# A change to a kernel

A Trainium2 kernel in Tile. Each change is traced through the code before it is run; then its result is given, and at the end why.

## The inputs

From the reference program:

~~~python
D_MODEL = 2048
BATCH = 1
SEQ = 256
DEPTH = 1
GRID_W = 64
N_MEM = 256
NA_HEADS = 8
NA_HEAD_DIM = 128
NA_MAX_ROWS = 8
NA_COLS = 16
RET_HEADS = 8
RET_QK_DIM = 128
RET_V_DIM = 256
RET_CHUNK = 128
ROPE_BASE = 10000.0
XA_HEADS = 4
XA_HEAD_DIM = 256
D_FF = 4 * D_MODEL
N_BRANCH = 3
EPS = 1e-6
NA_W = NA_HEADS * NA_HEAD_DIM
RET_QK_W = RET_HEADS * RET_QK_DIM
RET_V_W = RET_HEADS * RET_V_DIM
XA_W = XA_HEADS * XA_HEAD_DIM
IN_SPLITS = (NA_W, NA_W, NA_W, RET_QK_W, RET_QK_W, RET_V_W, RET_V_W, XA_W, D_MODEL, D_MODEL, D_MODEL)
D_IN = sum(IN_SPLITS)
kernel_name = 'hybrid_na_retention_memxattn_encoder'
_drawn_inputs = setup_inputs
def setup_inputs(seed: int = 0) -> dict:
    key = jax.random.key(seed)
    ks = jax.random.split(key, 24)
    f32 = jnp.float32
    def nrm(k, shape, scale):
        return jax.random.normal(k, shape, f32) * scale
    def gain(k, shape):
        return 1.0 + 0.02 * jax.random.normal(k, shape, f32)
    e = 5.0 + np.arange(RET_HEADS, dtype=np.float32)
    base_logit = jnp.asarray(np.log(np.power(2.0, e) - 1.0).astype(np.float32))
    return {
        'x': nrm(ks[0], (BATCH, SEQ, D_MODEL), 1.0),
        'mem': nrm(ks[1], (BATCH, N_MEM, D_MODEL), 1.0),
        'norm_mix_g': gain(ks[2], (DEPTH, D_MODEL)),
        'w_in': nrm(ks[3], (DEPTH, D_MODEL, D_IN), D_MODEL ** -0.5),
        'na_q_norm_g': gain(ks[4], (DEPTH, NA_HEAD_DIM)),
        'na_k_norm_g': gain(ks[5], (DEPTH, NA_HEAD_DIM)),
        'na_rpb': nrm(ks[6], (DEPTH, NA_HEADS, 2 * NA_MAX_ROWS - 1, 2 * NA_COLS - 1), 0.02),
        'ret_decay_logit_fwd': base_logit[None] + nrm(ks[7], (DEPTH, RET_HEADS), 0.01),
        'ret_decay_logit_bwd': base_logit[None] + nrm(ks[8], (DEPTH, RET_HEADS), 0.01),
        'ret_gn_g': gain(ks[9], (DEPTH, RET_V_W)),
        'mem_norm_g': gain(ks[10], (DEPTH, D_MODEL)),
        'w_mem_kv': nrm(ks[11], (DEPTH, D_MODEL, 2 * XA_W), D_MODEL ** -0.5),
        'xa_q_norm_g': gain(ks[12], (DEPTH, XA_HEAD_DIM)),
        'xa_k_norm_g': gain(ks[13], (DEPTH, XA_HEAD_DIM)),
        'w_br_na': nrm(ks[14], (DEPTH, NA_W, D_MODEL), NA_W ** -0.5),
        'w_br_ret': nrm(ks[15], (DEPTH, RET_V_W, D_MODEL), RET_V_W ** -0.5),
        'w_br_mem': nrm(ks[16], (DEPTH, XA_W, D_MODEL), XA_W ** -0.5),
        'w_out': nrm(ks[17], (DEPTH, D_MODEL, D_MODEL), D_MODEL ** -0.5),
        'norm_ffn_g': gain(ks[18], (DEPTH, D_MODEL)),
        'w_ff1': nrm(ks[19], (DEPTH, D_MODEL, D_FF), D_MODEL ** -0.5),
        'w_ff2': nrm(ks[20], (DEPTH, D_FF, D_MODEL), D_FF ** -0.5),
    }
def setup_inputs(seed=0):
    import zlib
    import numpy as np
    out = dict(_drawn_inputs(seed))
    spreads = {}
    factors = {'norm_mix_g': 3.82,
     'na_q_norm_g': 113.234,
     'na_k_norm_g': 35.403,
     'na_rpb': 200.0,
     'ret_gn_g': 22.584,
     'mem_norm_g': 21.984,
     'xa_q_norm_g': 21.981,
     'xa_k_norm_g': 8.0,
     'norm_ffn_g': 12.071}
    for name, (base, spread) in spreads.items():
        noise = np.random.default_rng([zlib.crc32(name.encode()), seed]).standard_normal(out[name].shape)
        drawn = base * np.exp(spread * noise) if base else spread * noise
        out[name] = __import__('jax').numpy.asarray(drawn.astype(out[name].dtype))
    for name, factor in factors.items():
        out[name] = (out[name] * factor).astype(out[name].dtype)
    return out
~~~

## The kernel

This version passes the check below. Parts that the changes do not touch are left out, as marked.

~~~python
import math
from contextlib import ExitStack
import numpy as np
from numpy.lib.stride_tricks import sliding_window_view
import concourse.bass as bass
import concourse.tile as tile
from concourse import mybir
from concourse.masks import make_identity
from concourse._compat import with_exitstack
F32 = mybir.dt.float32
F32R = mybir.dt.float32r
AF = mybir.ActivationFunctionType
ALU = mybir.AluOpType
AX = mybir.AxisListType
P = 128
D = 2048
S = 256
NT = S // P
KT = D // P
CW = 512
UK = 2
DFF = 4 * D
GRID_W = 64
NA_H, NA_D = 8, 128
RET_H, RET_QK, RET_V = 8, 128, 256
XA_H, XA_D = 4, 256
EPS = 1e-6
GAINS = [("g_mix", KT), ("g_ffn", KT), ("g_mem", KT), ("g_gn", KT), ("ret_logits", 2 * RET_H),
         ("gq", 1), ("gk", 1), ("gxq", 2), ("gxk", 2)]
TABLES = [("mask", S), ("cos", NT * 64), ("sin", NT * 64), ("dist_f", 3 * P), ("dist_b", 3 * P)]
class Task:
    def __init__(self, gen, after=()):
        self.gen = gen
        self.after = list(after)
        self.done = False
        self.want, self.not_before = None, 0
    def ready(self, now):
        return now >= self.not_before and all(a.done for a in self.after)
    def step(self, now):
        try:
            want = next(self.gen)
        except StopIteration:
            self.done = True
            return
        self.want, delay = want if want is not None else (None, 1)
        self.not_before = now + delay
@with_exitstack
def encoder_layer(ctx: ExitStack, tc: tile.TileContext, a, out):
    nc = tc.nc
    const = ctx.enter_context(tc.tile_pool(name="const", bufs=1))
    wp = ctx.enter_context(tc.tile_pool(name="wp", bufs=4))
    qp = ctx.enter_context(tc.tile_pool(name="qp", bufs=30))
    wk = ctx.enter_context(tc.tile_pool(name="wk", bufs=12))
    st = ctx.enter_context(tc.tile_pool(name="st", bufs=4))
    ps_m = ctx.enter_context(tc.tile_pool(name="ps_m", bufs=2, space=bass.MemoryType.PSUM))
    ps_t = ctx.enter_context(tc.tile_pool(name="ps_t", bufs=2, space=bass.MemoryType.PSUM))
    ps_s = ctx.enter_context(tc.tile_pool(name="ps_s", bufs=2, space=bass.MemoryType.PSUM))
    f = lambda t: t.bitcast(F32)
    def load_pack(name, parts, after=None):
        t = const.tile([P, sum(w for _, w in parts)], F32, name=f"c_{name}")
        if after is not None:
# ... lines 62 to 68 left out
    cst = load_pack("gains", GAINS)
    warm = const.tile([P, 1], F32, name="warm")
    nc.vector.memset(warm, 0.0)
    nc.scalar.activation(warm, warm, AF.Copy)
    def split(hi, lo, src, scale=None):
        if scale is None:
            nc.scalar.activation(hi, src, AF.Copy)
            nc.vector.tensor_tensor(lo, src, f(hi), op=ALU.subtract)
        else:
            nc.scalar.activation(hi, src, AF.Copy, scale=scale)
            nc.vector.scalar_tensor_tensor(lo, src, scale, f(hi), op0=ALU.mult, op1=ALU.subtract)
    def mm3(o, lh, ll, rh, rl, start, stop):
        nc.tensor.matmul(o, lhsT=lh, rhs=rh, start=start, stop=False)
        nc.tensor.matmul(o, lhsT=lh, rhs=rl, start=False, stop=False)
        nc.tensor.matmul(o, lhsT=ll, rhs=rh, start=False, stop=stop)
    def t2(name, dt=F32):
        return wk.tile([P, NT, S], dt, name=name, tag="t2")
    def t2f(name):
        return t2(name).rearrange("p t s -> p (t s)")
    def quad(name, dt=F32R):
        return qp.tile([P, 4, S], dt, name=name, tag="quad")
    def quad_f(name):
        return quad(name, F32).rearrange("p a s -> p (a s)").rearrange("p (t c) -> p t c", t=NT)
    class Lhs:
        def __init__(self, name):
            self.name, self.q = name, {}
        def quads(self, i):
            if i not in self.q:
                self.q[i] = [quad(f"{self.name}{i}_{x}") for x in ("hi", "lo")]
            return self.q[i]
# ... lines 99 to 111 stand in the diff
        u = st.tile([P, 8], F32, name="rs_u")
        y0 = st.tile([P, 8], F32, name="rs_y0")
        t = st.tile([P, 8], F32, name="rs_t")
        y = st.tile([P, 8], F32, name="rs_y") if dst is None else dst
        nc.gpsimd.tensor_scalar(u[:, :n], ss, 1.0 / count, EPS, op0=ALU.mult, op1=ALU.add)
        nc.gpsimd.tensor_tensor(y0[:, :n], u[:, :n], neg_half[:, :n], op=ALU.pow)
        nc.vector.tensor_tensor(t[:, :n], y0[:, :n], y0[:, :n], op=ALU.mult)
        nc.vector.tensor_tensor(t[:, :n], t[:, :n], u[:, :n], op=ALU.mult)
        nc.vector.tensor_scalar(t[:, :n], t[:, :n], -0.5, 1.5, op0=ALU.mult, op1=ALU.add)
        nc.vector.tensor_tensor(y[:, :n], y0[:, :n], t[:, :n], op=ALU.mult)
        return y
    hT = Lhs("hT")
    r_x = const.tile([P, 8], F32, name="r_x")
    r_m = const.tile([P, 8], F32, name="r_m")
    def load_T(src, k0, n=UK):
        xt = t2("xt_in")
        for j in range(0, UK, n):
            nc.sync.dma_start(xt[:, j:j + n, :], src[:, k0 + j:k0 + j + n, :])
        return xt
    def split_T(dst, xt, g, k0):
        for j in range(UK):
            split(*dst.at(k0 + j), xt[:, j, :], g[:, k0 + j:k0 + j + 1])
    def stats_task(src, dst):
        nh = D // CW
        ss = const.tile([P, NT, nh], F32, name=f"ss_{src.tensor.name}")
        for h in range(nh):
            for t in range(NT):
                xx = wk.tile([P, CW], F32, name="x_in", bufs=1)
                nc.sync.dma_start(xx, src[t * P:(t + 1) * P, h * CW:(h + 1) * CW])
                yield
                nc.scalar.activation(xx, xx, AF.Square, accum_out=ss[:, t, h:h + 1])
        s2 = st.tile([P, NT], F32, name="s2")
        nc.vector.tensor_reduce(s2, ss, axis=AX.X, op=ALU.add)
        rsqrt_mean(s2, NT, D, dst)
    tasks = []
    def spawn(gen, after=()):
        t = Task(gen, after)
        tasks.append(t)
        return t
    def run_tasks(now, n=2):
        given = set()
        for t in list(tasks):
            if n == 0:
                break
            if t.ready(now) and t.want not in given:
                if t.want is not None:
                    given.add(t.want)
                t.step(now)
                n -= 1
# ... lines 161 to 179 stand in the diff
        for j, s in enumerate(parts(i)):
            nc.sync.dma_start(raw[:, s], w[u][:, s])
# ... lines 182 to 189 stand in the diff
        raw = raws.pop(i)
        hi = wp.tile([P, UK, CW], F32R, name="w_hi")
        lo = wp.tile([P, UK, CW], F32R, name="w_lo")
        for s in parts(i):
# ... lines 194 to 222 stand in the diff
    def transposes(src, blocks):
        pt = ps_t.tile([P, 4, P], F32, name="pt")
        for j, b in enumerate(blocks):
            nc.tensor.transpose(pt[:, j, :], src[:, b * P:(b + 1) * P], ident)
        return pt
    def new_T(name):
        return [quad(f"{name}_{x}") for x in ("hi", "lo")]
    def normed_T(acc, r, width, gains, dstT):
        nh = CW // width
        raw = []
        for t in range(NT):
            q = t2f("qraw")
            nc.scalar.activation(q, acc[t], AF.Copy)
            raw.append(q)
        def go():
            yield None, 1 if len(units_done) > KT else 5
            ssq = st.tile([P, NT, 4], F32, name="ssq")
            for t in range(NT):
                sq = t2f("junk")
                nc.scalar.activation(sq, raw[t], AF.Square, scale=r[:, t:t + 1])
                nc.vector.tensor_reduce(ssq[:, t, :nh], sq.rearrange("p (h d) -> p h d", h=nh), axis=AX.X, op=ALU.add)
                yield
            ssv = ssq[:, :, :nh] if nh == 4 else ssq[:, :, 0:nh]
            if nh == 4:
                y = rsqrt_mean(ssq.rearrange("p t h -> p (t h)"), NT * nh, width)
                ys = [y[:, t * nh:(t + 1) * nh] for t in range(NT)]
            else:
                ys = []
                for t in range(NT):
                    ys.append(rsqrt_mean(ssv[:, t, :], nh, width))
            for t in range(NT):
                nc.vector.tensor_scalar_mul(ys[t][:, :nh], ys[t][:, :nh], r[:, t:t + 1])
                rv = raw[t].rearrange("p (h d) -> p h d", h=nh)
                nc.vector.tensor_tensor(
                    rv, rv, ys[t][:, :nh].unsqueeze(2).broadcast_to([P, nh, width]), op=ALU.mult)
            yield "pt", 4
            for t in range(NT):
                pt = transposes(raw[t], range(4))
                for js, g in gains:
                    split(dstT[0][:, js, t * P:(t + 1) * P], dstT[1][:, js, t * P:(t + 1) * P],
                          pt[:, js, :], g)
                if t == 0:
                    yield "pt", 1
        return go()
    def new_v():
        return [quad(f"v_{x}").rearrange("p a s -> p (a s)").rearrange("p (t c) -> p t c", t=NT)
                for x in ("hi", "lo")]
    def evac_v(acc, r, v):
        for t in range(NT):
            split(v[0][:, t, :], v[1][:, t, :], acc[t], r[:, t:t + 1])
    def transposed_split(e):
        pt = ps_t.tile([P, 2, S], F32, name="pt")
        for qt in range(NT):
            for kt in range(NT):
                nc.tensor.transpose(pt[:, kt, qt * P:(qt + 1) * P], e[:, qt, kt * P:(kt + 1) * P], ident)
        pT = [t2(f"pT_{x}", F32R) for x in ("hi", "lo")]
        split(pT[0], pT[1], pt)
        return pT
    def softmax_rows(e, src, m):
        nm = st.tile([P, 1], F32, name="nm")
        nc.vector.tensor_scalar_mul(nm, m, -1.0)
        sm = st.tile([P, 1], F32, name="sm", bufs=8)
        nc.scalar.activation(e, src, AF.Exp, bias=nm, accum_out=sm)
        ri = st.tile([P, 1], F32, name="ri")
        nc.vector.reciprocal(ri, sm)
        nc.vector.tensor_scalar_mul(e, e, ri)
    na_env = {}
    def na_head(h, qkT, j, v, hv, oT):
        bias = t2("na_bias")
        nc.gpsimd.dma_start(bias, a["rpb"][h])
        yield None, 2
        nc.vector.tensor_tensor(bias, bias, cst["mask"].unsqueeze(1).broadcast_to([P, NT, S]), op=ALU.add)
        yield "ps", 2
        s = ps_s.tile([P, NT, S], F32, name="ps")
        for qt in range(NT):
            q = slice(qt * P, (qt + 1) * P)
            mm3(s[:, qt, :], qkT[0][:, j, q], qkT[1][:, j, q], qkT[0][:, 2 + j, :], qkT[1][:, 2 + j, :], True, True)
# ... lines 300 to 309 left out
        o = ps_s.tile([P, NT, S], F32, name="ps")
        for kt in range(NT):
# ... lines 312 to 316 left out
        s = ps_s.tile([P, NT, S], F32, name="ps")
# ... lines 318 to 330 left out
        o = ps_s.tile([P, NT, S], F32, name="ps")
# ... lines 332 to 337 left out
    def decay_task():
# ... lines 339 to 342 left out
        V = nc.vector
        V.scalar_tensor_tensor(ax, x, -1.0, x, op0=ALU.mult, op1=ALU.max)
        nc.scalar.activation(z, ax, AF.Exp, scale=-1.0)
        V.tensor_scalar(p_, z, 2.0, None, op0=ALU.add)
        V.reciprocal(p_, p_)
        V.tensor_tensor(s_, z, p_, op=ALU.mult)
        V.tensor_tensor(q, s_, s_, op=ALU.mult)
# ... lines 350 to 353 left out
        V.scalar_tensor_tensor(p_, p_, 1.0, s_, op0=ALU.add, op1=ALU.mult)
        V.tensor_scalar(lg, x, 0.0, None, op0=ALU.min)
# ... lines 356 to 367 left out
    def ret_qk(acc, dstT):
        rot = []
        for t in range(NT):
# ... lines 371 to 373 left out
            cos, sin = cst["cos"][:, t], cst["sin"][:, t]
# ... lines 375 to 377 left out
            nc.vector.scalar_tensor_tensor(
                q.rearrange("p (n d) -> p n d", d=64), acc[t].rearrange("p (n d) -> p n d", d=64),
                rt, cos.unsqueeze(1).broadcast_to([P, 8, 64]), op0=ALU.mult, op1=ALU.mult)
            nc.vector.scalar_tensor_tensor(bv[:, :, 0, :], av[:, :, 1, :], rt, sb4, op0=ALU.mult, op1=ALU.mult)
            nc.vector.scalar_tensor_tensor(bv[:, :, 1, :], av[:, :, 0, :], rt, sb4, op0=ALU.mult, op1=ALU.mult)
            qv = q.rearrange("p (n x d) -> p n x d", x=2, d=64)
            nc.vector.tensor_tensor(qv[:, :, 0, :], qv[:, :, 0, :], bv[:, :, 0, :], op=ALU.subtract)
            nc.vector.tensor_tensor(qv[:, :, 1, :], qv[:, :, 1, :], bv[:, :, 1, :], op=ALU.add)
            rot.append(q)
        def go():
            for t in range(NT):
                yield "pt", 2 - t
                pt = transposes(rot[t], range(4))
                split(dstT[0][:, :, t * P:(t + 1) * P], dstT[1][:, :, t * P:(t + 1) * P], pt)
        return go()
    def ret_head(h, j, qkT, v, gs, oT):
        Fd = na_env["Fd"]
        yield "ps", 2
        s = ps_s.tile([P, NT, S], F32, name="ps")
        for kt in range(NT):
            k = slice(kt * P, (kt + 1) * P)
            mm3(s[:, kt, :], qkT[0][:, 2 + j, k], qkT[1][:, 2 + j, k], qkT[0][:, j, :], qkT[1][:, j, :], True, True)
        pr = t2("pr")
        for kt in range(NT):
            nc.vector.tensor_tensor(pr[:, kt, :], s[:, kt, :], Fd[h][:, P * (1 - kt):P * (1 - kt) + S], op=ALU.mult)
        prT = [t2(f"prT_{x}", F32R) for x in ("hi", "lo")]
        split(prT[0], prT[1], pr)
        yield "ps", 2
        o = ps_s.tile([P, NT, S], F32, name="ps")
        c = slice(j * RET_V, (j + 1) * RET_V)
        for qt in range(NT):
            q = slice(qt * P, (qt + 1) * P)
            for kt in range(NT):
                mm3(o[:, qt, :], prT[0][:, kt, q], prT[1][:, kt, q], v[0][:, kt, c], v[1][:, kt, c],
                    kt == 0, kt == NT - 1)
# ... lines 413 to 417 left out
        rstd = rsqrt_mean(mv[:, :, 1], NT, 1)
        z = t2("z")
        for qt in range(NT):
            nc.vector.tensor_scalar(z[:, qt, :], o[:, qt, :], mv[:, qt, 0:1], rstd[:, qt:qt + 1],
                                    op0=ALU.subtract, op1=ALU.mult)
        nc.vector.tensor_tensor(z, z, gs[:, :, c], op=ALU.mult)
        yield "pt", 3
        pt = ps_t.tile([P, 2, S], F32, name="pt")
        for qt in range(NT):
            for et in range(2):
                nc.tensor.transpose(pt[:, et, qt * P:(qt + 1) * P], z[:, qt, et * P:(et + 1) * P], ident)
        for et in range(2):
            g = cst["g_gn"][:, 2 * h + et:2 * h + et + 1]
            split(*oT.at(2 * h + et), pt[:, et, :], g)
    def w_chunk(name, c):
        return a[name][c]
    def consts_task():
        make_identity(nc, ident)
        nc.vector.tensor_scalar_mul(cst["gq"], cst["gq"], NA_D ** -0.5)
        nc.vector.tensor_scalar_mul(cst["gxq"], cst["gxq"], XA_D ** -0.5)
        yield None, 14
        cst.update(load_pack("tables", TABLES, r_x[:, 0:1]))
        for n in ("cos", "sin"):
            cst[n] = cst[n].rearrange("p (t d) -> p t d", t=NT)
    spawn(consts_task())
    spawn(stats_task(a["x"], r_x))
    memT = Lhs("memT")
    def mem_task():
        xt = []
        for k in range(0, KT + 2 * UK, UK):
            if k < KT:
                xt.append(load_T(a["memT"], k))
# ... lines 450 to 457 stand in the diff
        wi[0] += 1
        return w_chunk("w_in", c)
    for g in range(2):
        st_g = {"tasks": [], "T": []}
        def done_qk(acc, st_g=st_g):
            T = new_T("na_qkT")
            st_g["T"].append(T)
            st_g["tasks"].append(spawn(normed_T(acc, r_x, NA_D, [
                (slice(0, 2), cst["gq"][:, 0:1]), (slice(2, 4), cst["gk"][:, 0:1])], T)))
        def done_v(acc, st_g=st_g, g=g):
            v = new_v()
            evac_v(acc, r_x, v)
            for hh in range(4):
                spawn(na_head(4 * g + hh, st_g["T"][hh // 2], hh % 2, v, hh, env["oT_na"]),
                      [st_g["tasks"][hh // 2]])
        chunk(win(), hT, KT, done_qk)
        chunk(win(), hT, KT, done_qk)
        chunk(win(), hT, KT, done_v)
    for g in range(2):
        st_g = {}
        def done_k(acc, st_g=st_g):
            st_g["k"] = new_T("xa_kT")
            st_g["tk"] = spawn(normed_T(acc, r_m, XA_D, [
                (slice(dt, 4, 2), cst["gxk"][:, dt:dt + 1]) for dt in range(2)], st_g["k"]))
        def done_v(acc, st_g=st_g):
            st_g["v"] = new_v()
            evac_v(acc, r_m, st_g["v"])
        def done_q(acc, st_g=st_g, g=g):
            st_g["q"] = new_T("xa_qT")
            tq = spawn(normed_T(acc, r_x, XA_D, [
                (slice(dt, 4, 2), cst["gxq"][:, dt:dt + 1]) for dt in range(2)], st_g["q"]))
            for j in range(2):
                spawn(xa_head(2 * g + j, st_g["q"], st_g["k"], st_g["v"], j, env["oT_mem"]), [tq, st_g["tk"]])
        chunk(w_chunk("w_mem_kv", 2 * g), memT, KT, done_k)
        chunk(w_chunk("w_mem_kv", 2 * g + 1), memT, KT, done_v)
        chunk(win(), hT, KT, done_q)
    def branch(wname, oT_key, nkt, first, last):
        for c in range(4):
            gate = {}
            def done_gate(acc, gate=gate):
                sg = quad_f("sg")
                for t in range(NT):
                    nc.scalar.activation(sg[:, t, :], acc[t], AF.Sigmoid, scale=r_x[:, t:t + 1])
                gate["sg"] = sg
            def done_br(acc, gate=gate, c=c):
                if first:
                    env["merged", c] = quad_f("merged")
                m = env["merged", c]
                for t in range(NT):
                    if first:
                        nc.vector.tensor_tensor(m[:, t, :], acc[t], gate["sg"][:, t, :], op=ALU.mult)
                    else:
                        tmp = t2f("junk")
                        nc.vector.tensor_tensor(tmp, acc[t], gate["sg"][:, t, :], op=ALU.mult)
                        nc.vector.tensor_tensor(m[:, t, :], m[:, t, :], tmp, op=ALU.add)
                if last:
                    def go():
                        for t in range(NT):
                            yield "pt", 2 - t
                            pt = transposes(m[:, t, :], range(4))
                            split(*env["mT"].at(4 * c, 4, slice(t * P, (t + 1) * P)), pt)
                    spawn(go())
            chunk(win(), hT, KT, done_gate)
            chunk(w_chunk(wname, c), env[oT_key], nkt, done_br)
    branch("w_br_na", "oT_na", 8, True, False)
    branch("w_br_mem", "oT_mem", 8, False, False)
    for g in range(4):
        st_g = {}
        def done_qk(acc, st_g=st_g):
            st_g["T"] = new_T("ret_qkT")
            st_g["t"] = spawn(ret_qk(acc, st_g["T"]))
        def done_v(acc, st_g=st_g):
            st_g["v"] = new_v()
            evac_v(acc, r_x, st_g["v"])
        def done_g(acc, st_g=st_g, g=g):
            gs = quad_f("gs")
            for t in range(NT):
                nc.scalar.activation(gs[:, t, :], acc[t], AF.Sigmoid, scale=r_x[:, t:t + 1])
                nc.vector.scalar_tensor_tensor(gs[:, t, :], acc[t], r_x[:, t:t + 1], gs[:, t, :],
                                               op0=ALU.mult, op1=ALU.mult)
            for j in range(2):
                spawn(ret_head(2 * g + j, j, st_g["T"], st_g["v"], gs, env["oT_ret"]), [st_g["t"]])
        chunk(win(), hT, KT, done_qk)
        chunk(win(), hT, KT, done_v)
# ... lines 542 to 548 stand in the diff
            for t in range(NT):
                nc.vector.tensor_tensor(x1[:, t, :], acc[t], x1[:, t, :], op=ALU.add)
            def go():
                for t in range(NT):
                    junk = t2f("junk")
                    nc.scalar.activation(junk, x1[:, t, :], AF.Square, accum_out=ss2[:, t, c:c + 1])
# ... lines 555 to 562 stand in the diff
                    for t in range(NT):
                        for j in range(2):
                            k = 4 * c + 2 * jj + j
# ... lines 566 to 604 stand in the diff
            do_split(i)
# ... lines 606 to 611 stand in the diff
            spawn(mem_task())
        if i == 100:
            spawn(decay_task())
        if i == u_out - 4:
            for c in range(4):
                env["x1", c] = quad_f("x1")
                nc.gpsimd.dma_start(env["x1", c],
                                    a["x"][:, c * CW:(c + 1) * CW].rearrange("(t p) d -> p t d", p=P))
        do_mm(i)
        units_done.append(i)
        run_tasks(i)
    i = n_units
    while tasks:
        run_tasks(i)
        i += 1
def _cols():
    na_w, rq_w, rv_w, xa_w = NA_H * NA_D, RET_H * RET_QK, RET_H * RET_V, XA_H * XA_D
    o = np.cumsum([0, na_w, na_w, na_w, rq_w, rq_w, rv_w, rv_w, xa_w, D, D, D])
    na_q, na_k, na_v, rq, rk, rv, rg, xq, g_na, g_ret, g_mem = o[:11]
    out = []
    def add(s, n):
        out.append(np.arange(s, s + n))
    for g in range(2):
        for p in range(2):
            h = 4 * g + 2 * p
            add(na_q + h * NA_D, 2 * NA_D)
            add(na_k + h * NA_D, 2 * NA_D)
        add(na_v + 4 * g * NA_D, 4 * NA_D)
    add(xq, xa_w)
    add(g_na, D)
    add(g_mem, D)
    for g in range(4):
        add(rq + 2 * g * RET_QK, 2 * RET_QK)
        add(rk + 2 * g * RET_QK, 2 * RET_QK)
        add(rv + 2 * g * RET_V, 2 * RET_V)
        add(rg + 2 * g * RET_V, 2 * RET_V)
    add(g_ret, D)
    return np.concatenate(out)
def _mem_cols():
    xa_w = XA_H * XA_D
    out = []
    for g in range(2):
        for s in (0, xa_w):
            out.append(np.arange(s + g * CW, s + (g + 1) * CW))
    return np.concatenate(out)
def _tiles(w, split_rows=1, uk=UK, cw=CW):
    k, n = w.shape
    kk = k // split_rows
    w = w.reshape(split_rows, kk // (uk * P), uk, P, n // cw, cw)
    w = w.transpose(0, 4, 1, 3, 2, 5)
    return np.ascontiguousarray(w).reshape(split_rows * (n // cw), kk // (uk * P), P, uk * cw)
def kernel(**inputs):
# ... lines 664 to 668 left out
    half = RET_QK // 2
    inv = np.power(f32(10000.0), -np.arange(half, dtype=f32) / f32(half))
    ang = np.arange(S, dtype=f32)[:, None] * inv[None, :]
    tok = lambda t: np.ascontiguousarray(t.reshape(NT, P, -1).transpose(1, 0, 2))
    colT = lambda t: np.ascontiguousarray(t.reshape(-1, P).T)
    xT = lambda t: np.ascontiguousarray(t.T.reshape(KT, P, S).transpose(1, 0, 2))
    c = np.arange(GRID_W)
    cs = np.clip(c - 8, 0, GRID_W - 16)
    ok = (c[None, :] >= cs[:, None]) & (c[None, :] < cs[:, None] + 16)
    mask = np.where(ok, f32(0), f32(-1e30))
    dist = np.arange(3 * P, dtype=f32)[None, :] - P - np.arange(P, dtype=f32)[:, None]
    rpb = sliding_window_view(
        np.pad(v["na_rpb"][0][:, 4:11], ((0, 0), (0, 0), (GRID_W - 16, GRID_W - 16))),
        GRID_W, axis=-1)[:, :, ::-1, :]
    bias = np.stack([rpb[:, 3 - r:7 - r].transpose(0, 2, 1, 3) for r in range(S // GRID_W)], axis=1)
    bias = bias.reshape(NA_H, NT, P, S).transpose(0, 2, 1, 3)
    arrays = {
        "x": v["x"][0], "mem": v["mem"][0],
        "xT": xT(v["x"][0]), "memT": xT(v["mem"][0]),
        "w_in": _tiles(v["w_in"][0][:, _cols()]),
# ... lines 689 to 695 stand in the diff
        "gxq": colT(v["xa_q_norm_g"][0]), "gxk": colT(v["xa_k_norm_g"][0]),
        "rpb": bias,
        "ret_logits": np.broadcast_to(
            np.concatenate([v["ret_decay_logit_fwd"][0], v["ret_decay_logit_bwd"][0]]), (P, 2 * RET_H)),
        "cos": tok(np.cos(ang).astype(f32)), "sin": tok(np.sin(ang).astype(f32)),
        "mask": np.tile(mask, (2, 4)),
        "dist_f": np.maximum(dist, f32(0)), "dist_b": np.maximum(-dist, f32(0)),
    }
    for name, parts in (("gains", GAINS), ("tables", TABLES)):
        arrays[name] = np.concatenate([arrays.pop(n).reshape(P, w) for n, w in parts], axis=1)
    arrays = {k: np.ascontiguousarray(x) for k, x in arrays.items()}
    nc = _bacc.Bacc("TRN2", target_bir_lowering=False, num_devices=1)
    aps = {k: nc.dram_tensor(f"in_{k}", x.shape, F32, kind="ExternalInput").ap() for k, x in arrays.items()}
    out = nc.dram_tensor("out_dram", (S, D), F32, kind="ExternalOutput").ap()
    with _tile.TileContext(nc) as tc:
        encoder_layer(tc, aps, out)
    r = _run(nc, [{f"in_{k}": x for k, x in arrays.items()}], core_ids=[0])
    return r.results[0]["out_dram"].reshape(1, S, D)
~~~

## The check

Each version is built for the chip and then run in the instruction-level simulator with its race detector on. The run must end, and the outputs must be finite and agree with the reference within bounds. A version can fail by a data race, a semaphore race, a deadlock, NaN or inf, wrong values, a read of memory that it has not written, or a refusal by the build. The simulator fills memory that was never written with NaN and refuses most reads of bytes that still belong to an earlier tile. Tile gives a tile its slot at its first write; tiles of one tag take their slots in the order in which the code first writes them, while other ready work may be reordered; a deadlock over slots is found when the kernel is built. The race detector takes semaphore waits and drains, with what follows from them, as order. Queue order serves between TensorE's matmuls and transposes, except in the row-tile case below; on another engine it does not order a compute instruction's write after an earlier compute instruction's read, whatever the distance. It also counts as data races, when nothing orders them, two engines on one PSUM bank and 32-partition quadrant, reads included; two matmuls from different row tiles of one tiling mode into one bank and quadrant; and two Pool instructions in which different Q7 cores both read or both write the same 16 partitions, the cores being counted from each operand's start partition. A wait on an engine's compute instruction covers its earlier compute instructions. Most reads of SBUF or PSUM bytes last written under another tensor's name are refused, padding included.

## Change 1, to the kernel above

~~~diff
--- before.py
+++ after.py
@@ -99,13 +99,6 @@
         def at(self, k, n=None, tok=slice(None)):
             ks = k % 4 if n is None else slice(k % 4, k % 4 + n)
             return [t[:, ks, tok] for t in self.quads(k // 4)]
-    class Rhs:
-        def __init__(self, name):
-            self.name, self.q = name, {}
-        def at(self, k):
-            if k // 2 not in self.q:
-                self.q[k // 2] = quad(f"{self.name}{k // 2}")
-            return self.q[k // 2][:, k % 2 * 2:k % 2 * 2 + 2, :]
     neg_half = const.tile([P, 8], F32, name="neg_half")
     nc.vector.memset(neg_half, -0.5)
     def rsqrt_mean(ss, n, count, dst=None):
@@ -161,19 +154,21 @@
                 if t.done:
                     tasks.remove(t)
     units = []
-    def chunk(w, x, nkt, done):
-        uk = UK if isinstance(x, Lhs) else 2 * UK
-        nu = nkt // uk
+    def chunk(w, x, nkt, done, to=None):
+        nu = nkt // UK
         state = {}
         for u in range(nu):
-            units.append((w, u, x, u * uk, u == 0, u == nu - 1, done, state))
+            (units if to is None else to).append((w, u, x, u * UK, u == 0, u == nu - 1, done, state))
+    class Product:
+        def __init__(self, mm, acts):
+            self.mm, self.acts = mm, acts
     units_done = []
     raws, splits, x_in = {}, {}, []
     def parts(i):
         n = 2 if i == 0 else 1
         return [slice(j * UK * CW // n, (j + 1) * UK * CW // n) for j in range(n)]
     def issue(i):
-        if i >= len(units):
+        if i >= len(units) or isinstance(units[i], Product):
             return
         w, u = units[i][0], units[i][1]
         raw = wp.tile([P, UK * CW], F32, name="raw", bufs=5)
@@ -182,8 +177,13 @@
             if j == 0 and i < KT // UK:
                 x_in.append(load_T(a["xT"], i * UK, 1 if i == 0 else UK))
         raws[i] = raw
+    def split_w(raw):
+        hi = wp.tile([P, UK, CW], F32R, name="w_hi")
+        lo = wp.tile([P, UK, CW], F32R, name="w_lo")
+        split(hi.rearrange("p k c -> p (k c)"), lo.rearrange("p k c -> p (k c)"), raw)
+        return hi, lo
     def do_split(i):
-        if i >= len(units):
+        if i >= len(units) or isinstance(units[i], Product):
             return
         if i < KT // UK:
             split_T(hT, x_in.pop(0), cst["g_mix"], i * UK)
@@ -194,29 +194,18 @@
             split(hi.rearrange("p k c -> p (k c)")[:, s], lo.rearrange("p k c -> p (k c)")[:, s], raw[:, s])
         splits[i] = (hi, lo)
     def do_mm(i):
+        if isinstance(units[i], Product):
+            units[i].mm()
+            return
         _, _, x, k0, first, last, done, state = units[i]
         if first:
             state["acc"] = [ps_m.tile([P, CW], F32, name=f"acc{t}") for t in range(NT)]
         hi, lo = splits.pop(i)
-        if isinstance(x, Lhs):
-            kts = [(k, t) for k in range(UK) for t in range(NT)]
-            for k, t in (sorted(kts, key=lambda kt: kt[1]) if last else kts):
-                mm3(state["acc"][t], *x.at(k0 + k, tok=slice(t * P, (t + 1) * P)),
-                    hi[:, k, :], lo[:, k, :],
-                    first and k == 0, last and k == UK - 1)
-        else:
-            for b in range(2):
-                acc = state["acc"][b].rearrange("p (x s) -> p x s", x=2)
-                for k in range(2 * UK):
-                    c = (k % 2) * S + b * P
-                    wh, wl = (t[:, k // 2, c:c + P] for t in (hi, lo))
-                    xs = x.at(k0 + k)
-                    end = last and k == 2 * UK - 1
-                    if end:
-                        nc.tensor.matmul(acc[:, 0, :], lhsT=wl, rhs=xs[:, 0, :], start=False, stop=False)
-                    nc.tensor.matmul(acc, lhsT=wh, rhs=xs, start=first and k == 0, stop=end)
-                    if not end:
-                        nc.tensor.matmul(acc[:, 0, :], lhsT=wl, rhs=xs[:, 0, :], start=False, stop=False)
+        kts = [(k, t) for k in range(UK) for t in range(NT)]
+        for k, t in (sorted(kts, key=lambda kt: kt[1]) if first or last else kts):
+            mm3(state["acc"][t], *x.at(k0 + k, tok=slice(t * P, (t + 1) * P)),
+                hi[:, k, :], lo[:, k, :],
+                first and k == 0, last and k == UK - 1)
         if last:
             done(state["acc"])
     ident = const.tile([P, P], F32, name="ident")
@@ -450,8 +439,8 @@
             if k >= 2 * UK:
                 split_T(memT, xt.pop(0), cst["g_mem"], k - 2 * UK)
             yield
-    env = {n: Lhs(n) for n in ("oT_na", "oT_mem", "oT_ret", "mT", "fT0", "fT1", "fT2", "fT3")}
-    env["h2T"] = Rhs("h2T")
+    NPAIR = DFF // (2 * CW)
+    env = {n: Lhs(n) for n in ["oT_na", "oT_mem", "oT_ret", "mT", "h2T"] + [f"fT{p}" for p in range(NPAIR)]}
     wi = [0]
     def win():
         c = wi[0]
@@ -542,7 +531,45 @@
         chunk(win(), hT, KT, done_g)
     branch("w_br_ret", "oT_ret", 16, False, True)
     ss2 = const.tile([P, NT, 4], F32, name="ss2")
-    r2 = const.tile([P, NT], F32, name="r2")
+    r2 = const.tile([P, 8], F32, name="r2")
+    forms = {}
+    def forms_task():
+        for n in ("A11", "A12", "A22", "S1", "S2", "S3", "S4"):
+            forms[n] = [quad(f"h2_{n}_{x}").rearrange("p a s -> p (a s)").rearrange("p (k s) -> p k s", s=P)
+                        for x in ("hi", "lo")]
+        def put(n, k, src):
+            split(*[t[:, k:k + 2, :] for t in forms[n]], src)
+        for b in range(4):
+            y = []
+            for half in range(2):
+                k = 8 * half + 2 * b
+                xn = t2("xn")
+                for t in range(NT):
+                    nc.scalar.activation(xn[:, t, :], env["x1", k // 4][:, t, (k % 4) * P:(k % 4 + 2) * P], AF.Copy,
+                                         scale=r2[:, t:t + 1])
+                yield "pt", 1
+                pt = ps_t.tile([P, 2, S], F32, name="pt")
+                for t in range(NT):
+                    for j in range(2):
+                        nc.tensor.transpose(pt[:, j, t * P:(t + 1) * P], xn[:, t, j * P:(j + 1) * P], ident)
+                yy = t2("h2y")
+                for j in range(2):
+                    nc.scalar.activation(yy[:, j, :], pt[:, j, :], AF.Copy, scale=cst["g_ffn"][:, k + j:k + j + 1])
+                y.append(yy)
+            a11, a21 = (y[0][:, :, t * P:(t + 1) * P] for t in range(NT))
+            a12, a22 = (y[1][:, :, t * P:(t + 1) * P] for t in range(NT))
+            for n, x in (("A11", a11), ("A12", a12), ("A22", a22)):
+                put(n, 2 * b, x)
+            yield
+            s12, s34 = (t2(n).rearrange("p a s -> p (a s)").rearrange("p (f k s) -> p f k s", f=2, k=2)
+                        for n in ("s12", "s34"))
+            V = nc.vector
+            for o, x0, x1, op in ((s12[:, 0], a22, a21, ALU.subtract), (s12[:, 1], a11, s12[:, 0], ALU.subtract),
+                                  (s34[:, 0], a11, a21, ALU.add), (s34[:, 1], a12, s12[:, 1], ALU.subtract)):
+                V.tensor_tensor(o, x0, x1, op=op)
+            for n, x in (("S1", s12[:, 0]), ("S2", s12[:, 1]), ("S3", s34[:, 0]), ("S4", s34[:, 1])):
+                put(n, 2 * b, x)
+            yield
     for c in range(4):
         def done_o(acc, c=c):
             x1 = env["x1", c]
@@ -555,8 +582,7 @@
                 if c == 3:
                     s = st.tile([P, NT], F32, name="s2")
                     nc.vector.tensor_reduce(s, ss2, axis=AX.X, op=ALU.add)
-                    nc.vector.tensor_scalar(s, s, 1.0 / D, EPS, op0=ALU.mult, op1=ALU.add)
-                    nc.vector.reciprocal(r2, s)
+                    rsqrt_mean(s, NT, D, r2)
                 for jj in range(2):
                     yield "pt", 2 - jj
                     pt = ps_t.tile([P, 2, S], F32, name="pt")
@@ -566,39 +592,163 @@
                             nc.tensor.transpose(pt[:, j, t * P:(t + 1) * P], x1[:, t, (k % 4) * P:(k % 4 + 1) * P], ident)
                     for j in range(2):
                         k = 4 * c + 2 * jj + j
-                        hl = env["h2T"].at(k)
-                        split(hl[:, 0, :], hl[:, 1, :], pt[:, j, :], cst["g_ffn"][:, k:k + 1])
+                        split(*env["h2T"].at(k), pt[:, j, :], cst["g_ffn"][:, k:k + 1])
+                if c == 3:
+                    yield None, 4
+                    spawn(forms_task())
             spawn(go())
         chunk(w_chunk("w_out", c), env["mT"], KT, done_o)
-    NQ = 4
-    for qd in range(NQ):
-        for c in range(8):
-            def done_f1(acc, c=c, qd=qd):
-                y = t2("ff1")
-                for b in range(2):
-                    ab = acc[b].rearrange("p (x s) -> p x s", x=2)
-                    nc.scalar.activation(y[:, b, :], ab[:, 1, :], AF.Copy)
-                    nc.vector.tensor_tensor(y[:, b, :], ab[:, 0, :], y[:, b, :], op=ALU.add)
-                nc.vector.scalar_tensor_tensor(y, y, 0.0, y, op0=ALU.max, op1=ALU.mult)
-                split(*env[f"fT{qd}"].at(2 * c, 2), y)
-            chunk(w_chunk("w_ff1", qd * 8 + c), env["h2T"], KT, done_f1)
+    def put_f(p, c, t, y, pt):
+        for j in range(4):
+            nc.tensor.transpose(pt[:, j, :], y[:, j * P:(j + 1) * P], ident)
+        split(*env[f"fT{p}"].at(4 * c, 4, slice(t * P, (t + 1) * P)), pt)
+    for c in range(2):
+        def done_f1(acc, c=c):
+            ys = []
+            for t in range(NT):
+                y = t2f("ff1")
+                nc.scalar.activation(y, acc[t], AF.Relu, scale=r2[:, t:t + 1])
+                ys.append(y)
+            def go():
+                for t in range(NT):
+                    nc.scalar.activation(ys[t], ys[t], AF.Square)
+                for t in range(NT):
+                    yield "pt", 1
+                    put_f(0, c, t, ys[t], ps_t.tile([P, 4, P], F32, name="pt"))
+            spawn(go())
+        chunk(w_chunk("w_ff1", c), env["h2T"], KT, done_f1)
+    ff2 = []
+    for p in range(NPAIR):
         for c in range(4):
-            def done_f2(acc, c=c, qd=qd):
+            def done_f2(acc, c=c, p=p):
                 x1 = env["x1", c]
                 for t in range(NT):
-                    last = qd == NQ - 1
+                    last = p == NPAIR - 1
                     n = 2 if last and c == 3 and t == NT - 1 else 1
                     for b in range(n):
                         bs = slice(b * CW // n, (b + 1) * CW // n)
-                        nc.vector.scalar_tensor_tensor(x1[:, t, bs], acc[t][:, bs], r2[:, t:t + 1], x1[:, t, bs],
-                                                       op0=ALU.mult, op1=ALU.add)
+                        nc.vector.tensor_tensor(x1[:, t, bs], acc[t][:, bs], x1[:, t, bs], op=ALU.add)
                         if last:
                             nc.sync.dma_start(out[t * P:(t + 1) * P, c * CW + bs.start:c * CW + bs.stop],
                                               x1[:, t, bs])
-            chunk(w_chunk("w_ff2", qd * 4 + c), env[f"fT{qd}"], KT, done_f2)
+            chunk(w_chunk("w_ff2", p * 4 + c), env[f"fT{p}"], 8, done_f2, ff2)
+    ring, bank = {}, {}
+    def open_rings():
+        for n in ("b1", "b2"):
+            ring[n] = [quad(f"{n}_{i}", F32).rearrange("p a s -> p (a s)") for i in range(2)]
+    def open_banks():
+        for n, pool, kw in (("X", ps_s, dict(name="ps")), ("M3", ps_s, dict(name="ps")), ("M5", ps_t, dict(name="pt")),
+                            ("M7", ps_t, dict(name="pt")), ("M6", ps_m, dict(name="acc0")),
+                            ("M4", ps_m, dict(name="acc1"))):
+            bank[n] = pool.tile([P, CW], F32, **kw)
+    def product(b, form, k, hl, start, stop):
+        hi, lo = hl
+        ah, al = forms[form]
+        for j in range(UK):
+            mm3(bank[b], ah[:, UK * k + j, :], al[:, UK * k + j, :], hi[:, j, :], lo[:, j, :],
+                start and j == 0, stop and j == UK - 1)
+    L_SPLIT, L_LOAD = 3, 5
+    def seven(p, out_units):
+        w1, w2 = w_chunk("w_ff1", 2 * p), w_chunk("w_ff1", 2 * p + 1)
+        V = nc.vector
+        e = {}
+        NK = 4
+        def raw_load(key, src):
+            e[key] = wp.tile([P, UK * CW], F32, name="raw", bufs=5)
+            nc.sync.dma_start(e[key], src)
+        def ring_load(n, k, src):
+            if not ring:
+                open_rings()
+            nc.sync.dma_start(ring[n][k % 2], src)
+        def ring_add(n, k, src):
+            nc.gpsimd.dma_start(ring[n][k % 2], src, accum_op=ALU.add)
+        def do(key, raw, add=None):
+            if add is not None:
+                V.tensor_tensor(raw, raw, add, op=ALU.add)
+            e[key] = split_w(raw)
+        def m1(k):
+            def mm():
+                if not bank:
+                    open_banks()
+                product("X", "A11", k, e.pop(("s1", k)), k == 0, k == NK - 1)
+                if k == NK - 1:
+                    e["u2"] = t2f("u2")
+                    nc.scalar.activation(e["u2"], bank["X"], AF.Copy)
+            return Product(mm, [(L_LOAD, lambda: raw_load(("r1", k), w1[k])),
+                                (L_SPLIT, lambda: do(("s1", k), e.pop(("r1", k))))])
+        def m2(k):
+            def mm():
+                product("X", "A12", k, e.pop(("s2", k)), False, k == NK - 1)
+                if k == NK - 1:
+                    y = e["c11"] = t2f("c11")
+                    nc.scalar.activation(y, bank["X"], AF.Relu)
+                    nc.scalar.activation(y, y, AF.Square)
+            return Product(mm, [(L_LOAD, lambda: raw_load(("r21", k), w1[NK + k])),
+                                (L_SPLIT, lambda: do(("s2", k), e[("r21", k)]))])
+        def m3(k):
+            def mm():
+                product("M3", "S4", k, e.pop(("s3", k)), k == 0, k == NK - 1)
+            return Product(mm, [(8, lambda: ring_load("b2", k, w2[NK + k])),
+                                (L_SPLIT, lambda: do(("s3", k), ring["b2"][k % 2]))])
+        def m5(k):
+            def mm():
+                product("M5", "S1", k, e.pop(("s5", k)), k == 0, k == NK - 1)
+            return Product(mm, [(12, lambda: ring_load("b1", k, w1[k])),
+                                (9, lambda: ring_add("b1", k, w2[k])),
+                                (L_SPLIT, lambda: do(("s5", k), ring["b1"][k % 2]))])
+        def m6(k):
+            def pre():
+                do(("s6", k), ring["b1"][k % 2], ring["b2"][k % 2])
+                ring_add("b2", k, w2[k])
+            def mm():
+                product("M6", "S2", k, e.pop(("s6", k)), k == 0, k == NK - 1)
+                if k == NK - 1:
+                    V.tensor_tensor(e["u2"], bank["M6"], e["u2"], op=ALU.subtract)
+                    e["c12"] = t2f("c12")
+                    V.tensor_tensor(e["c12"], bank["M5"], e["u2"], op=ALU.add)
+                    V.tensor_tensor(e["c12"], bank["M3"], e["c12"], op=ALU.add)
+            return Product(mm, [(L_SPLIT, pre)])
+        def m4(k):
+            def mm():
+                product("M4", "A22", k, e.pop(("s4", k)), k == 0, k == NK - 1)
+            return Product(mm, [(L_SPLIT, lambda: do(("s4", k), ring["b1"][k % 2], e.pop(("r21", k))))])
+        def m7(k):
+            def mm():
+                product("M7", "S3", k, e.pop(("s7", k)), k == 0, k == NK - 1)
+                if k == NK - 1:
+                    u3 = e["u2"]
+                    V.tensor_tensor(u3, u3, bank["M7"], op=ALU.subtract)
+                    e["c22"] = t2f("c22")
+                    V.tensor_tensor(e["c22"], bank["M5"], u3, op=ALU.add)
+                    V.tensor_tensor(u3, bank["M4"], u3, op=ALU.add)
+                    e["c21"] = u3
+                    spawn(out_task())
+            return Product(mm, [(L_SPLIT, lambda: do(("s7", k), ring["b2"][k % 2]))])
+        def out_task():
+            for n, scale in (("c12", 1.0), ("c21", 1.0), ("c22", -1.0)):
+                nc.scalar.activation(e[n], e[n], AF.Relu, scale=scale)
+                nc.scalar.activation(e[n], e[n], AF.Square)
+            for n, c, t, b in (("c11", 0, 0, "M6"), ("c12", 1, 0, "M3"), ("c21", 0, 1, "M7"), ("c22", 1, 1, "M5")):
+                yield None, 1
+                put_f(p, c, t, e[n], bank[b].rearrange("p (j s) -> p j s", j=4))
+        out_units += [m1(k) for k in range(NK)]
+        for k in range(NK):
+            out_units += [m3(k), m5(k)] + ([m7(k - 1)] if k else []) + [m6(k), m2(k), m4(k)]
+        out_units.append(m7(NK - 1))
+    LAG = 5
+    for p in range(1, NPAIR):
+        sv = []
+        seven(p, sv)
+        n = 16 - (LAG if p == 1 else 0)
+        for i, x in enumerate(sv):
+            units.append(x)
+            for _ in range((i + 1) * n // len(sv) - i * n // len(sv)):
+                units.append(ff2.pop(0))
+    units.extend(ff2)
     LOADS, SPLITS = 4, 2
     n_units = len(units)
-    u_out = n_units - 256 - 32
+    u_out = next(i for i, u in enumerate(units) if u[2] is env["mT"])
+    LEAD = 12
     for i in range(LOADS):
         issue(i)
         if i < SPLITS:
@@ -606,6 +756,11 @@
     for i in range(n_units):
         issue(i + LOADS)
         do_split(i + SPLITS)
+        for j in range(i, min(i + LEAD + 1, n_units)):
+            if isinstance(units[j], Product):
+                for lead, fn in units[j].acts:
+                    if lead == j - i:
+                        fn()
         if i == 20:
             spawn(stats_task(a["mem"], r_m))
         if i == 28:
@@ -689,7 +844,7 @@
         "w_mem_kv": _tiles(v["w_mem_kv"][0][:, _mem_cols()]),
         "w_br_na": _tiles(v["w_br_na"][0]), "w_br_mem": _tiles(v["w_br_mem"][0]),
         "w_br_ret": _tiles(v["w_br_ret"][0]), "w_out": _tiles(v["w_out"][0]),
-        "w_ff1": _tiles(v["w_ff1"][0], 1, 2 * UK, CW // 2), "w_ff2": _tiles(v["w_ff2"][0], 4),
+        "w_ff1": _tiles(v["w_ff1"][0]), "w_ff2": _tiles(v["w_ff2"][0], 8),
         "g_mix": colT(v["norm_mix_g"][0]), "g_mem": colT(v["mem_norm_g"][0]), "g_ffn": colT(v["norm_ffn_g"][0]),
         "g_gn": colT(v["ret_gn_g"][0]),
         "gq": colT(v["na_q_norm_g"][0]), "gk": colT(v["na_k_norm_g"][0]),
~~~

### Trace

1. Hunks, in order.
 - `Rhs` goes; `h2T` becomes an `Lhs` (tag `quad`, hi and lo apart).
 - `chunk` always uses `UK` and may fill another list; `Product` units carry `mm` and timed `acts`.
 - `issue`/`do_split` skip `Product`; `split_w` uses tags `w_hi`, `w_lo`; `do_mm` drops the stationary-weight branch.
 - `env` gains `fT4..fT7`; `r2` is [P,8].
 - `forms_task`: 14 quads, `pt` banks, tag `t2`.
 - `done_o` takes `rsqrt_mean` and spawns `forms_task` after a delay of 4.
 - FF1 chunks 0 and 1 stay plain; `ff2` is a separate list.
 - Rings (4 quads), six held PSUM banks, `seven(p)`, interleaving, `LEAD`.
 - The main loop runs acts; host layouts of `w_ff1` and `w_ff2` change.

2. Is the seven-product algebra right? With B11=w1[k], B21=w1[4+k], B12=w2[k], B22=w2[4+k]: S1=A22-A21, S2=A11-S1, S3=A11+A21, S4=A12-S2. M6-M1+M5+M3 leaves A11B12+A12B22, which is c12. u3=M6-M1-M7 is A21B11-A22(B11+B12+B22). Adding M4=A22(B11+B12+B22+B21) gives A21B11+A22B21, which is c21. M5+u3 is -(A21B12+A22B22), and `scale` -1.0 for c22 restores the sign. The values are right once every operand is in place.

3. Do ring contents match? b1 = w1[k], then `ring_add` of w2[k], then `s6` adds b2 (B22), then `s4` adds r21. b2 = B22 is used by s3, and after `pre` gains w2[k] for s7. In each k the order is m3, m5, m6, m2, m4, with m7(k) in the next k, which agrees.

4. Layouts: `_tiles(w_ff1)` gives 16 chunks of 8 units [P, 1024]; `w1[NK + k]` reaches 7. `_tiles(w_ff2, 8)` gives 32 chunks of 4 units; `nkt` 8 gives 4 units. No index runs out.

5. PSUM: `acc0`, `acc1` with bufs 2 are four banks, `pt` two, `ps` two: eight. X and M3 take `ps`, M5 and M7 take `pt`. Could M5 or M7 starve a later `pt` user? `forms_task` uses `pt` too, so its timing must be counted.

6. Let j0 be the last `w_out` unit. `done_o(3)` runs in `do_mm(j0)` and its `go` is stepped in `run_tasks(j0)`: squares, `r2`, then `yield "pt", 2`. It resumes at j0+2, yields `"pt", 1`, resumes at j0+3, and yields `None, 4`. It resumes at j0+7 and spawns `forms_task`. `run_tasks` walks `list(tasks)`, a copy, so the first step of `forms_task` is at j0+8 at the earliest.

7. Steps of `forms_task`. Each b has four yields: `"pt", 1` for half 0, `"pt", 1` for half 1, a bare one after the A puts, a bare one after the S puts. Each is at least one unit, since `not_before = now + delay` and a task is stepped once per `run_tasks`. So the A puts of b happen in step 4b+2, at unit j0+8+4b+2: b=0 at j0+10, b=1 at j0+14, b=2 at j0+18, b=3 at j0+22. The S puts follow one unit later. The first-chunk `go` also wants `pt`, but it stands behind `forms_task` in the list, so it does not slow it.

8. Units after j0: FF1 chunk 0 is j0+1..j0+8, chunk 1 is j0+9..j0+16 (16/2 = 8 units each). Then p=1: `len(sv)` = 4+5+6+6+6+1 = 28 and n = 16-5 = 11. After i=0: 11//28 = 0. After i=1: 22//28 = 0. After i=2: 33//28 = 1, so one FF2 unit. Thus m1(0)=j0+17, m1(1)=j0+18, m1(2)=j0+19, FF2 at j0+20, m1(3)=j0+21.

9. `product("X", "A11", k, ...)` reads `ah[:, UK * k + j, :]`. k=0 reads rows 0,1, put at j0+10: written. k=1 reads 2,3, put at j0+14: written. k=2 reads 4,5, put in `run_tasks(j0+18)`, before `do_mm(j0+19)`: written, by one unit. k=3 reads 6,7 in `do_mm(j0+21)`, yet `put("A11", 6, ...)` comes in `run_tasks(j0+22)`, after `do_mm(j0+22)`. The read is traced before the write.

10. Can another line save it? Tile derives dependencies from the traced order, so a read issued first gets no wait on a write issued later; the later write would instead wait on the read. Nothing else writes `h2_A11_hi` or `_lo`: `put` is the sole writer. Could `forms_task` run faster? `run_tasks(i)` is called once per unit and the smallest delay is 1. Could `go` in `done_o` start earlier? It is spawned only at j0. Any contention would only make it later. The bytes of rows 6,7 in that quad slot (one of 30) are unwritten under this name and hold an earlier quad's data or NaN.

11. The rest. M3's first unit m3(0) is j0+22 and needs S4 rows 0,1, put at j0+11: closed. The `pt` question of step 5: m5(0) is sv[5], with one FF2 unit before it, so j0+23, and M5 is first written there; the last `pt` tile of `forms_task` is at j0+22. That closes by one unit.

12. Quads: x1 4, h2T 8, forms 14, fT0's first pair 2, b1_0 and b2_0 make 30 by j0+14. fT0's second pair comes at j0+17, b1_1 at j0+18 and b2_1 at j0+21, all after h2T's last read at j0+16. Later x1 4 + forms 14 + rings 4 + two fT of 4 make 30. `w_hi`: split lead 3 gives units i..i+3, four live against bufs 4. No slot cycle is seen.

13. fT1: `out_task` starts at its m7(3), ends four units later, and FF2 of p=1 first reads after five leftover FF2 units of p=0. Written in time.

14. Weighing: algebra, layouts, slots and bank counts hold. The fault that is certain on every schedule is m1(3) of p=1 reading A11 rows 6 and 7 one unit before `forms_task` writes them. Since the simulator refuses this read of bytes belonging to an earlier tile, that refusal would come before any NaN reaches an output. The forecast is a read of memory not written under that tile.

Verdict before the run: it reads memory that it has not written, or goes out of bounds (chance of passing: 5 in 100).

### Result

The version read memory that it had not written, or went out of bounds.

~~~text
RuntimeError: Attempt to read data for sbuf tensor h2_A11_hi_9473 (id: 1725) accessed memory that's potentially conflicting with
  - oT_ret0_hi_5682 (line 89, id: 1077)
~~~

## Why change 1 failed

Another version passed the same check. Against the failing version (the hunks that bear on the fault; 3 others are left out):

~~~diff
--- before.py
+++ after.py
@@ -560,7 +560,6 @@
             a12, a22 = (y[1][:, :, t * P:(t + 1) * P] for t in range(NT))
             for n, x in (("A11", a11), ("A12", a12), ("A22", a22)):
                 put(n, 2 * b, x)
-            yield
             s12, s34 = (t2(n).rearrange("p a s -> p (a s)").rearrange("p (f k s) -> p f k s", f=2, k=2)
                         for n in ("s12", "s34"))
             V = nc.vector
@@ -569,7 +568,6 @@
                 V.tensor_tensor(o, x0, x1, op=op)
             for n, x in (("S1", s12[:, 0]), ("S2", s12[:, 1]), ("S3", s34[:, 0]), ("S4", s34[:, 1])):
                 put(n, 2 * b, x)
-            yield
     for c in range(4):
         def done_o(acc, c=c):
             x1 = env["x1", c]
@@ -594,7 +592,6 @@
                         k = 4 * c + 2 * jj + j
                         split(*env["h2T"].at(k), pt[:, j, :], cst["g_ffn"][:, k:k + 1])
                 if c == 3:
-                    yield None, 4
                     spawn(forms_task())
             spawn(go())
         chunk(w_chunk("w_out", c), env["mT"], KT, done_o)
~~~

The trace of the program issues a matmul on `A11` before `forms_task` writes its last rows. Let j0 be the last `w_out` unit. `go` spawns `forms_task` at j0+7 because of `yield None, 4`; its first step is at j0+8. Four yields per `b` place the `A11` puts at j0+10, j0+14, j0+18 and j0+22. The units m1(0) to m1(3) stand at j0+17, j0+18, j0+19 and j0+21, and `ah[:, UK * k + j, :]` with k=3 reads rows 6 and 7. Their sole writer, `put(n, 2 * b, x)` with b=3, comes one unit later. The slot still holds `oT_ret0_hi`, the tensor the message names; it gives no row, so k=3 is likely, by count.

The rule is in the check's text: most reads of bytes last written under another name are refused. From the code, a read traced before its write gets no wait on it.

The repair drops `yield None, 4` and both bare yields. Two steps per `b` from j0+4 put the last rows at j0+12, before j0+17. That cures the order. A chip would multiply stale bytes into the p=1 result, giving wrong values (not run).

The trace in hindsight. Steps 6 to 9 decided it: spawn at j0+7, four steps per `b`, `A11` rows 6 and 7 put at j0+22, read at j0+21. Recounted, these hold.

Step 12 is false in "fT0's second pair comes at j0+17": `forms_task` holds `"pt"` at j0+17 and j0+18, so that put is stepped at j0+19. Its total of 30 quads and its conclusion still stand.

The result settles step 10's doubt over what the slot holds: an earlier quad, `oT_ret0_hi`. The algebra, rings and PSUM counts of steps 2 to 5 recount correctly, but this failing run does not test the algebra or the ring contents. No step rested on left-out lines, and no second fault was named.

To carry over. When a change adds a stepped task that produces operands for scheduled units, count the unit at which each slice is written, including every yield and spawn delay, against the unit that first reads it, up to the last slice.
